# A change to a kernel

A Trainium2 kernel in raw Bass. Each change is traced through the code before it is run; then its result is given, and at the end why.

## The inputs

From the reference program:

~~~python
D_MODEL = 1024
BATCH = 1
SEQ = 512
DEPTH = 1
SSD_EXPAND = 2
SSD_D_INNER = SSD_EXPAND * D_MODEL
SSD_HEAD_DIM = 64
SSD_N_HEADS = SSD_D_INNER // SSD_HEAD_DIM
SSD_N_GROUPS = 4
SSD_D_STATE = 128
SSD_CONV = 4
SSD_CHUNK = 128
SSD_CONV_DIM = SSD_D_INNER + 2 * SSD_N_GROUPS * SSD_D_STATE
ATT_HEAD_DIM = 64
ATT_N_HEADS = D_MODEL // ATT_HEAD_DIM
ATT_N_KV = 4
ATT_WINDOW = 128
ATT_BLOCK = 128
ATT_SCALE = ATT_HEAD_DIM ** -0.5
ROPE_THETA = 500000.0
ROPE_DIM = ATT_HEAD_DIM // 4
MOE_N_GROUPS = 8
MOE_EXPERTS_PER_GROUP = 8
MOE_N_EXPERTS = MOE_N_GROUPS * MOE_EXPERTS_PER_GROUP
MOE_TOP_K = 2
MOE_D_FF = 256
MOE_BLOCK = 128
RMS_EPS = 1e-6
COL_Z = SSD_D_INNER
COL_XBC = SSD_CONV_DIM
COL_DT = SSD_N_HEADS
COL_Q = ATT_N_HEADS * ATT_HEAD_DIM
COL_K = ATT_N_KV * ATT_HEAD_DIM
COL_V = ATT_N_KV * ATT_HEAD_DIM
COL_GATE = D_MODEL
IN_COLS = COL_Z + COL_XBC + COL_DT + COL_Q + COL_K + COL_V + 2 * COL_GATE
DEPTH_2 = 2
N_META = 16
BLOCK_Q = 128
SB_HEADS = 16
EPS = 1e-6
def setup_inputs(seed=0):
    out = dict(first_inputs(seed))
    for name, value in second_inputs(seed + 1).items():
        if name != "x":
            out[name + "_2"] = value
    return out
def setup_inputs(seed=0):
    import zlib
    import numpy as np
    out = dict(_drawn_inputs(seed))
    spreads = {}
    factors = {'ssd_norm_g': 2.845,
     'q_norm_g': 8.0,
     'k_norm_g': 7.701,
     'sinks': 64.0,
     'b_router_group': 4.063,
     'b_router_expert': 4.328,
     'kv_norm_g_2': 2.823,
     'kv_k_norm_g_2': 6.59,
     'b_norm_g_2': 5.737,
     'b_q_norm_g_2': 5.703,
     'b_subln_g_2': 3.027}
    for name, (base, spread) in spreads.items():
        noise = np.random.default_rng([zlib.crc32(name.encode()), seed]).standard_normal(out[name].shape)
        drawn = base * np.exp(spread * noise) if base else spread * noise
        out[name] = __import__('jax').numpy.asarray(drawn.astype(out[name].dtype))
    for name, factor in factors.items():
        out[name] = (out[name] * factor).astype(out[name].dtype)
    return out
~~~

## The kernel

This version passes the check below. Parts that the changes do not touch are left out, as marked.

~~~python
import math
from contextlib import ExitStack
import numpy as np
import concourse.bass as bass
from concourse import mybir
F32 = mybir.dt.float32
F32R = mybir.dt.float32r
I32 = mybir.dt.int32
ACT = mybir.ActivationFunctionType
ALU = mybir.AluOpType
AX = mybir.AxisListType
SET_EXP_LN, SET_TRIG, SET_SILU, SET_SIGMOID = 6, 9, 18, 2
NEG = -1.0e30
T2 = 528
TILES2 = [(0, 128), (128, 256), (256, 384), (384, 512), (512, 528)]
# ... lines 16 to 27 left out
    def up(self, *key):
        self.n += 1
        if key:
            self.at[key] = self.n
        return self.sem, 1
# ... lines 33 to 36 left out
    def to(self, *key):
        return self.sem, self.at[key] if self.counted else 1
    def now(self):
        return self.sem, self.n
class Use:
# ... lines 42 to 50 left out
    def free(self, sig, *key):
        inc = sig.up(*key)
        self.frees[id(sig)] = (sig.sem, sig.n)
        return inc
# ... lines 55 to 63 left out
    def take(self, *key):
        u, j = self.of(*key), self.i % len(self.aps)
        self.i += 1
        u.ap, u.prior, self.latest[j] = self.aps[j], self.latest[j], u
        if self.sems:
            u.sig = self.sems[j]
            u.again()
        return u
    def of(self, *key):
        if key not in self.found:
            self.found[key] = Use(self.aps[0])
        return self.found[key]
# ... lines 76 to 82 left out
        rows, cols = key
# ... lines 84 to 87 left out
class Part:
    def __init__(self, stack, nc, name, n, dt=F32):
        self.t, self.n, self.at = stack.enter_context(nc.sbuf_tensor(name, [128, n], dt)), n, 0
    def take(self, n):
        self.at += n
        assert self.at <= self.n, (self.at, self.n)
        return self.t[:, self.at - n:self.at]
    def tiles(self, k, n):
        return self.take(k * n).rearrange("p (k n) -> p k n", n=n)
    def ring(self, k, n):
        return [self.take(n) for _ in range(k)]
def bc(ap, n):
    return ap.unsqueeze(len(ap.shape)).to_broadcast([*ap.shape, n])
def bmid(ap, n):
    return ap.unsqueeze(1).to_broadcast([ap.shape[0], n, ap.shape[1]])
# ... lines 103 to 115 left out
    for base in (0, 64):
# ... lines 117 to 125 left out
    for base in (0, 8, 64, 72):
# ... lines 127 to 134 left out
    for base in (0, 8, 64, 72):
# ... lines 136 to 145 left out
    def cols(v):
        return np.ascontiguousarray(v.reshape(-1, 128).T)
# ... lines 148 to 164 left out
def build(nc, d, out):
    ctx = ExitStack()
    with ctx:
# ... lines 168 to 172 left out
        def ring(aps, sems=None):
            r = Ring(aps, sems)
            rings.append(r)
            return r
# ... lines 177 to 208 left out
        BR, XR = ring(PB[0:4]), ring(PB[4:8])
        w_sems = [sig(f"w{i}_landed") for i in range(7)]
        R = tiles(8, T2)
        C = {}
# ... lines 213 to 230 left out
        base = top[0]
# ... lines 232 to 237 left out
        XS = tiles(4, 2048)
# ... lines 239 to 350 left out
        t1, t2, t3 = alloc(512), alloc(512), alloc(512)
# ... lines 352 to 460 left out
        X = Stage("xbc")
# ... lines 462 to 490 left out
        def xbc_act(e):
            table(e, SET_SILU)
            for i in range(25):
                piece_hi(e, i + 2)
                if i < 24:
# ... lines 496 to 508 left out
                    e.activation(CS.of(i).ap if i < 16 else xbc_dst(i), a.ap, ACT.Silu,
                                 bias=C["convb"][:, i:i + 1]).then_inc(*a.free(X.act, "silu", i))
# ... lines 511 to 542 left out
        NAC, EAC, DTE, CDC = tiles(4, 32), tiles(4, 32), tiles(4, 32), tiles(4, 32)
# ... lines 544 to 711 left out
        SB = ring([alloc(1024), A[:, rope_top - 1024:rope_top]])
        VEC = ring(bufs(3, 16))
# ... lines 714 to 718 left out
        Z_UNITS = [(a, ti) for a in range(8) for ti in range(4)]
# ... lines 720 to 730 left out
        def cols(i, n):
            return slice(i * n, i * n + n)
# ... lines 733 to 736 left out
        def mix_pe(e):
# ... lines 738 to 741 left out
            for what, i in MIX:
# ... lines 743 to 789 left out
                if what == "a0":
# ... lines 791 to 793 left out
                    for bb in range(2):
# ... lines 795 to 797 left out
                        pr = cols(bb, 64)
# ... lines 799 to 832 left out
                if what == "z":
                    a, ti = Z_UNITS[i]
# ... lines 835 to 848 left out
        def mix_act(e):
            for what, i in MIX:
                if what == "w":
                    piece_hi(e, i)
                if what == "s0":
# ... lines 854 to 857 left out
                    for half in range(2):
                        b = XR.of("decay", i, half)
                        e.wait_ge(*M.pe.to("decay", i, half))
                        for j in range(4):
                            h, jj = g * 8 + half * 4 + j, half * 4 + j
                            e.activation(x.ap[:, cols(jj, 128)], b.ap[:, cols(j, 128)], ACT.Exp,
                                         bias=NAC[:, c, h:h + 1]).then_inc(*b.free(M.act, "decay", i, jj))
                if what == "a0":
                    w = 256 if ATT_UNITS[i][0] else 128
                    q, sv = VEC.of(i), scores(SB.of(i).ap, w)
# ... lines 868 to 889 left out
        def mix_dve(e):
            for what, i in MIX:
# ... lines 892 to 900 left out
                if what == "s1":
                    g, c = SSD_UNITS[i]
                    hs, y = cols(g, 8), XS[:, c, cols(g, 512)]
# ... lines 904 to 929 left out
                if what == "a0":
# ... lines 931 to 935 left out
                    sv = scores(p.ap, w)
# ... lines 937 to 967 left out
                    e.tensor_scalar(z.ap, b.ap[:, 0:256], -80.0, None, ALU.max).then_inc(*ZS.dve.up("low", i))
# ... lines 969 to 974 left out
        def mix_pool(e):
# ... lines 976 to 979 left out
            for what, i in MIX:
                if what == "w":
                    piece_lo(e, i, True)
                if what == "s0":
                    g, c = SSD_UNITS[i]
                    hs, x = cols(g, 8), h8(XS[:, c, cols(g, 512)])
# ... lines 986 to 996 left out
                if what == "a0":
                    w = 256 if ATT_UNITS[i][0] else 128
                    q, sv = VEC.of(i), scores(SB.of(i).ap, w)
                    e.wait_ge(*M.dve.to("inverse", i))
                    e.tensor_tensor(sv, sv, bc(q.ap[:, 8:12], w), ALU.mult).then_inc(*q.free(M.pool, "probs", i))
                if what == "z":
                    a, ti = Z_UNITS[i]
# ... lines 1004 to 1200 left out
        def route_act(e):
# ... lines 1202 to 1220 left out
            e.activation(G8B, G8B, ACT.Exp).then_inc(*E.act.up("groups"))
            e.wait_ge(*E.dve.to("second"))
            e.activation(col(5), col(5), ACT.Exp).then_inc(*E.act.up("second"))
        def route_pe(e):
# ... lines 1225 to 1248 left out
            b, b2 = BR.take("rank"), BR.take("count")
# ... lines 1250 to 1258 left out
        def route_dve(e):
# ... lines 1260 to 1265 left out
            e.tensor_tensor(LG, b.ap[:, 0:288].rearrange("p (c n) -> p c n", n=72), bmid(C["rb"], 4), ALU.add).then_inc(*b.free(E.dve))
            def argfirst(values, n, mx, oh, tmp, idx):
# ... lines 1268 to 1273 left out
                e.tensor_tensor(tmp, oh, bmid(io, 4), ALU.add).then_inc(*E.dve.up())
# ... lines 1275 to 1277 left out
                e.tensor_tensor(oh, bmid(io, 4), bc(idx, n), ALU.is_equal).then_inc(*E.dve.up())
# ... lines 1279 to 1283 left out
            e.tensor_tensor(G8B, gl, bc(col(0), 8), ALU.subtract).then_inc(*E.dve.up("below"))
# ... lines 1285 to 1302 left out
            e.tensor_tensor(col(5), col(4), col(3), ALU.subtract).then_inc(*E.dve.up("second"))
# ... lines 1304 to 1312 left out
            b, b2 = BR.of("rank"), BR.of("count")
            e.wait_ge(*E.pe.to("rank"))
            e.tensor_copy(CNT, b2.ap[:, 0:64]).then_inc(*b2.free(E.dve))
# ... lines 1316 to 1319 left out
            e.tensor_tensor(STR, STR, CNT, ALU.subtract).then_inc(*E.dve.up())
            e.wait_ge(*E.dve.now())
            e.tensor_tensor(E64, b.ap[:, 0:256].rearrange("p (c n) -> p c n", n=64), bmid(STR, 4), ALU.add).then_inc(*b.free(E.dve))
# ... lines 1323 to 1350 left out
        def gather_act(e):
            for t in range(8):
                b = BR.of("gather", t, 1)
                e.wait_ge(*GA.pe.to(t, 1))
                e.activation(XSO[:, t, 512:1024], b.ap[:, :], ACT.Copy).then_inc(*b.free(GA.act, t))
# ... lines 1356 to 1450 left out
        def expert_act(e):
            table(e, SET_SILU)
            e.wait_ge(*E.dve.to("ints"))
            for what, i in EXPERT:
# ... lines 1455 to 1460 left out
                if what == "down":
# ... lines 1462 to 1464 left out
                    e.activation(o.ap[:, 512:1024], b.ap[:, :], ACT.Copy).then_inc(*b.free(F.act, "o", i))
                if what == "out":
                    for q in range(2):
# ... lines 1468 to 1470 left out
                        for j in range(2):
# ... lines 1472 to 1474 left out
                            e.activation(YSO[:, 4 * q:4 * q + 4, at], bv[:, :, cols(j, 64)],
                                         ACT.Copy).then_inc(*b.free(F.act, "y", 2 * i + j, q))
# ... lines 1477 to 1575 left out
        def wide_act(e):
            if not real(e):
                return
            with e.If(many(e)):
                with e.Fori(0, 64) as i:
# ... lines 1581 to 1586 left out
                    for t in range(8):
                        e.activation(YSO[:, t, bass.ds(v, 512)], PB[(t + 4) % 8][:, :], ACT.Copy).then_inc(f_y, 1)
# ... lines 1589 to 1617 left out
        def combine_act(e):
            e.wait_ge(*F.pe.to("oT", 31, 1))
            for s_ in range(8):
                for q in range(2):
                    b = XR.of("yk", s_, q)
                    e.wait_ge(*B.pe.to("yk", s_, q))
                    e.activation(YK[:, s_, cols(q, 512)], b.ap[:, :], ACT.Copy).then_inc(*b.free(B.act, "yk", s_, q))
            for s_ in range(1, 8, 2):
                b = XR.of("pwT", s_)
                e.wait_ge(*B.pe.to("pwT", s_))
                e.activation(PWA[:, s_, :], b.ap[:, :], ACT.Copy).then_inc(*b.free(B.act, "pwT", s_))
# ... lines 1629 to 1658 left out
        KW = ring(KEEP.ring(5, 1024), w_sems[0:5])
# ... lines 1660 to 1665 left out
        plan = []
# ... lines 1667 to 1669 left out
        AT_WAO = len(plan)
        plan += [(wao2, 0, 8, c, 128, None) for c in COLS8]
        MLP_ORDER = [("in", 0), ("in", 1), ("out", 0), ("in", 2), ("out", 1), ("in", 3), ("out", 2), ("out", 3)]
        AT_MLP = [len(plan), 0]
# ... lines 1674 to 1678 left out
        for p in range(4):
            plan += [(wkv, 0, 8, 256 * p + x, 128, C["kvg"]) for x in (0, 128)]
            plan += [(wqb, 0, 8, 256 * p + x, 128, C["bng"]) for x in (0, 128)]
            plan += [(wkv, k0, 4, 1024 + 256 * p, 256, C["kvg"]) for k0 in (0, 4)]
        AT_WBO = len(plan)
        plan += [(wbo, 0, 8, c, 128, None) for c in COLS8]
        AT_MLP[1] = len(plan)
        plan += mlp_plan(1)
        S = Stage("split")
        class Feed:
            def __init__(self):
                rings.append(self)
# ... lines 1691 to 1694 left out
        def split_parts(n):
            view, k0, nk, c0, nc_, gain = plan[n]
# ... lines 1697 to 1700 left out
        def split_sp(e):
            e.wait_ge(*B.dve.to("x2", 7))
            for n in range(len(plan)):
                view, k0, nk, c0, nc_, gain = plan[n]
# ... lines 1705 to 1709 left out
        def split_hi(e, upto):
            while hi_feed.n < min(upto, len(plan)):
                n = hi_feed.n
                hi_feed.n += 1
                u, w, gain, nk = KW.of(n), WS.take(n), plan[n][5], plan[n][2]
                x, hi, lo = split_parts(n)
                for s, v in w.before:
                    e.wait_ge(s, v)
                e.wait_ge(*u.landed())
                if gain is None:
                    e.activation(hi, x, ACT.Copy).then_inc(*S.act.up("hi", n))
                else:
                    k0 = plan[n][1]
# ... lines 1723 to 1729 stand in the diff
                n = feed.n
                feed.n += 1
                if on_dve(n) != dve:
                    continue
                u, gain, nk, k0 = KW.of(n), plan[n][5], plan[n][2], plan[n][1]
                x, hi, lo = split_parts(n)
                e.wait_ge(*S.act.to("hi", n))
                if gain is None:
                    e.tensor_tensor(lo, x, whole(hi), ALU.subtract).then_inc(*u.free(sig_, "lo", n))
                else:
                    for k in range(nk):
                        e.scalar_tensor_tensor(out=lo[:, k, :], in0=x[:, k, :], scalar=gain[:, k0 + k:k0 + k + 1],
                                               in1=whole(hi[:, k, :]), op0=ALU.mult, op1=ALU.subtract).then_inc(*u.free(sig_, "lo", n))
        def split_done(n):
            return (S.dve if on_dve(n) else S.pool).to("lo", n)
        program.append((None, None, None, None, split_sp))
        def linear_pe(e, Z, n, key, splits, ready=None):
            u = WS.of(n)
            x, hi, lo = split_parts(n)
            bs = [BR.take(*key, h) for h in range(len(splits))]
# ... lines 1750 to 1753 left out
            for k in range(8):
# ... lines 1755 to 1757 left out
                for b, (n0, n1) in zip(bs, splits):
# ... lines 1759 to 1762 left out
            m.then_inc(*u.free(Z.pe, *key))
        def norm_stage(Z, gains, splits, SQ, RS, XB, ready):
            def pe(e):
                for h, (n0, n1) in enumerate(splits):
# ... lines 1767 to 1778 left out
            def act(e):
# ... lines 1780 to 1782 left out
                for h, (n0, n1) in enumerate(splits):
# ... lines 1784 to 1791 left out
                    e.activation(t[:, 0:n], b.ap[:, 0:n], ACT.Ln, bias=C["eps"], scale=1.0 / 1024).then_inc(*b.free(Z.act))
                    e.wait_ge(*Z.act.now())
                    e.activation(t[:, 0:n], t[:, 0:n], ACT.Exp, scale=-0.5).then_inc(*Z.act.up("rs", h))
                for k in range(8):
                    for h, (n0, n1) in enumerate(splits):
                        x = XB.of(h, k)
                        e.wait_ge(*Z.dve.to("x", h, k))
                        e.activation(HH[:, k, n0:n1], x.ap[:, 0:n1 - n0], ACT.Copy).then_inc(*Z.act.up("hi", h, k))
            def dve(e):
                for s, v in ready():
                    e.wait_ge(s, v)
                for h, (n0, n1) in enumerate(splits):
# ... lines 1804 to 1809 left out
                for k in range(8):
                    for h, (n0, n1) in enumerate(splits):
# ... lines 1812 to 1814 left out
                        e.wait_ge(*Z.act.to("rs", h))
                        if gains is None:
                            e.tensor_tensor(x.ap[:, 0:n], R[:, k, n0:n1], t[:, 0:n], ALU.mult).then_inc(*Z.dve.up("x", h, k))
                        else:
                            e.scalar_tensor_tensor(out=x.ap[:, 0:n], in0=R[:, k, n0:n1], scalar=gains[:, k:k + 1], in1=t[:, 0:n],
                                                   op0=ALU.mult, op1=ALU.mult).then_inc(*Z.dve.up("x", h, k))
            def pool(e):
                for k in range(8):
                    for h, (n0, n1) in enumerate(splits):
                        x = XB.of(h, k)
                        e.wait_ge(*Z.act.to("hi", h, k))
                        e.tensor_tensor(HL[:, k, n0:n1], x.ap[:, 0:n1 - n0], whole(HH[:, k, n0:n1]), ALU.subtract).then_inc(*x.free(Z.pool, "lo", h, k))
            return pe, act, dve, pool
# ... lines 1828 to 1834 stand in the diff
        NA1 = Stage("norma")
        SQA, RSA, XBA = ring(P.ring(2, 264)), P.ring(2, 264), ring(P.ring(3, 264))
        MT = P.take(1024)
        d_cs2, d_meta = sig("cs2_landed"), sig("meta_landed")
        norma = norm_stage(NA1, C["ang"], HALVES2, SQA, RSA, XBA, lambda: [NA1.dve.to("meta")])
        def norma_sp(e):
            e.wait_ge(*B.dve.to("x2", 7))
            e.dma_start(CS2, d["cs2"]).then_inc(*d_cs2.land(0))
            e.dma_start(MT[0:16, :], d["meta_tokens_2"]).then_inc(*d_meta.land(0))
        def norma_pe(e):
            b = BR.take("meta")
            for s, v in b.before:
                e.wait_ge(s, v)
            e.wait_ge(*d_meta.to(0))
            for k in range(8):
                m = e.transpose(b.ap[:, k * 16:k * 16 + 16], MT[0:16, cols(k, 128)], C["ident"][0:16, 0:16])
            m.then_inc(*NA1.pe.up("meta"))
            norma[0](e)
        def norma_act(e):
            table(e, SET_EXP_LN)
            norma[1](e)
        def norma_dve(e):
            b = BR.of("meta")
            e.wait_ge(*NA1.pe.to("meta"))
            e.tensor_copy(R[:, :, 0:16], b.ap[:, 0:128].rearrange("p (k n) -> p k n", n=16)).then_inc(*b.free(NA1.dve, "meta"))
            norma[2](e)
# ... lines 1861 to 1886 stand in the diff
            for what, i in ATTA:
                if what == "lin":
                    p, j = i
                    n = atta_weights(p, j)
                    if j < 4:
# ... lines 1892 to 1898 stand in the diff
                        e.wait_ge(*split_done(n))
                        e.wait_ge(*split_done(n + 1))
                        ws = [split_parts(n), split_parts(n + 1)]
                        o = b.ap[0:t1 - t0, 0:256]
                        for k in range(8):
                            x, hi, lo = ws[k // 4]
                            e.matmul(o, HH[:, k, t0:t1], hi[:, k % 4, :], start=k == 0, stop=False, skip_group_check=True)
                            e.matmul(o, HH[:, k, t0:t1], lo[:, k % 4, :], start=False, stop=False, skip_group_check=True)
# ... lines 1907 to 1952 stand in the diff
                    p, j = i
                    split_hi(e, atta_weights(p, j) + (2 if j < 4 else 3))
                    if j < 4:
                        b = BR.of("qk", p, j, 0)
                        O_, scale = (QS, 0.125) if j < 2 else (KS, 1.0)
# ... lines 1958 to 1989 stand in the diff
                    p, j = i
                    split_lo(e, atta_weights(p, j) + (2 if j < 4 else 3), True)
                    if j < 4:
                        b = BR.of("qk", p, j, 1)
                        O_, scale = (QS, 0.125) if j < 2 else (KS, 1.0)
# ... lines 1995 to 2035 stand in the diff
        def outa_pe(e):
# ... lines 2037 to 2044 stand in the diff
                split_hi(e, n + 2)
        def outa_pool(e):
            for k in range(0, 8, 2):
                e.wait_ge(*OA.act.to("hi", k))
                e.tensor_tensor(HL[:, k, :], OS[:, k, :], whole(HH[:, k, :]), ALU.subtract).then_inc(*OA.pool.up("lo", k))
            split_lo(e, AT_WAO + 9, False)
        def outa_dve(e):
            for k in range(1, 8, 2):
                e.wait_ge(*OA.act.to("hi", k))
                e.tensor_tensor(HL[:, k, :], OS[:, k, :], whole(HH[:, k, :]), ALU.subtract).then_inc(*OA.dve.up("lo", k))
            for i, n in WAO:
                split_lo(e, n + 2, True)
                e.wait_ge(*OA.pe.to("oa", i))
                for h, (n0, n1) in enumerate(HALVES2):
                    b, r = BR.of("oa", i, h), R[:, i, n0:n1]
                    e.tensor_tensor(r, r, b.ap[:, 0:n1 - n0], ALU.add).then_inc(*b.free(OA.dve, "x", i))
        program.append((outa_pe, outa_act, outa_dve, outa_pool, None))
        def mlp_stage(layer, splits, before):
            mine = ExitStack()
            Fp = Part(mine, nc, f"hidden{layer}", 32 * T2, F32R)
            Pm = Part(mine, nc, f"mlp{layer}", 4 * 512 + 5 * 512)
            HB_ = [(Fp.tiles(8, T2), Fp.tiles(8, T2)) for _ in range(2)]
            SQ, RS, five = ring(Pm.ring(2, 512)), Pm.ring(2, 512), Pm.ring(5, 512)
            XB, RX = ring(five), ring(five)
# ... lines 2069 to 2071 left out
            order = [(f, q, i, AT_MLP[layer] + 8 * j + i) for j, (f, q) in enumerate(MLP_ORDER) for i in range(8)]
# ... lines 2073 to 2096 left out
            def act(e):
                nrm[1](e)
                for f, q, i, n in order:
                    split_hi(e, n + 2)
                    if f == "in":
# ... lines 2102 to 2105 left out
                        for h, (n0, n1) in enumerate(splits):
# ... lines 2107 to 2111 left out
                            e.activation(yh[:, i, n0:n1], x.ap[:, 0:n1 - n0], ACT.Copy).then_inc(*Z.act.up("hi", q, i, h))
# ... lines 2113 to 2127 left out
            def pool(e):
                nrm[3](e)
                for f, q, i, n in order:
                    split_lo(e, n + 2, False)
                    if f == "in":
                        yh, yl = HB_[q % 2]
                        for h, (n0, n1) in enumerate(splits):
                            x = RX.of(q, i, h)
                            e.wait_ge(*Z.act.to("hi", q, i, h))
                            e.tensor_tensor(yl[:, i, n0:n1], x.ap[:, 0:n1 - n0], whole(yh[:, i, n0:n1]),
                                            ALU.subtract).then_inc(*x.free(Z.pool, "lo", q, i, h))
# ... lines 2139 to 2143 left out
        stack = ExitStack()
        P = Part(stack, nc, "attention2", 16 * T2 + 8 * T2 + 5 * 1024 + 12 * 264 + 3 * 2 * T2 + 1280 + 24 + 16)
# ... lines 2146 to 2156 left out
        def normb_act(e):
            e.wait_ge(*NB.dve.to("lam"))
            e.activation(sm[:, 0:2], sm[:, 0:2], ACT.Exp).then_inc(*NB.act.up("lam"))
            normb[1](e)
        def normb_dve(e):
# ... lines 2162 to 2167 left out
            e.tensor_tensor(NLAM, sm[:, 1:2], sm[:, 0:1], ALU.subtract).then_inc(*NB.dve.up())
# ... lines 2169 to 2173 left out
        P.at = o
# ... lines 2175 to 2178 left out
        for step in range(36):
# ... lines 2180 to 2193 left out
        def attb_pe(e):
            for what, i in ATTB:
                if what == "lin":
# ... lines 2197 to 2200 left out
                    else:
                        ti = j - 4
                        t0, t1 = TILES2[ti]
# ... lines 2204 to 2215 left out
                        m.then_inc(*WS.of(n).free(PD.pe, "v", p, ti))
# ... lines 2217 to 2231 left out
                if what == "c0":
# ... lines 2233 to 2237 left out
                    for a in range(2):
                        pr = cols(a, 64)
# ... lines 2240 to 2274 left out
        def attb_act(e):
            for what, i in ATTB:
                if what == "lin":
                    p, j = i
                    split_hi(e, attb_weights(p, j) + (2 if j < 4 else 3))
                    if j < 4:
                        for h in range(2):
# ... lines 2282 to 2285 left out
                            e.activation(x.ap, b.ap[:, 0:264], ACT.Copy).then_inc(*PD.act.up("cp", p, j, h))
                            e.activation(q.ap, b.ap[:, 0:264], ACT.Square).then_inc(*b.free(PD.act, "sq", p, j, h))
                    elif j % 2:
                        b, r = BR.of("vb", p, j - 4), ksize(j - 4)
                        e.wait_ge(*PD.pe.to("v", p, j - 4))
                        e.activation(VD[0:r, j - 4, cols(p, 256)], b.ap[0:r, 0:256], ACT.Copy).then_inc(*b.free(PD.act, "v", p, j - 4))
                    if 0 <= j - 1 < 4:
                        for h in range(2):
                            b, q = XR.of("blkb", p, j - 1, h), HQ2.of(p, j - 1, h)
                            e.wait_ge(*PD.pe.to("blk", p, j - 1, h))
                            e.activation(q.ap, b.ap[:, 0:264], ACT.Ln, bias=C["eps"]).then_inc(*b.free(PD.act))
                            e.wait_ge(*PD.act.now())
                            e.activation(q.ap, q.ap, ACT.Exp, scale=-0.5).then_inc(*PD.act.up("rs", p, j - 1, h))
                if what == "c0":
# ... lines 2300 to 2303 left out
                    for h, (k0, k1) in enumerate(spans):
                        b = XR.of("score", i, 0, h)
                        e.wait_ge(*DA2.pe.to("score", i, 0, h))
                        e.activation(x.ap[:, k0:k1], b.ap[:, 0:k1 - k0], ACT.Copy, scale=0.125).then_inc(*b.free(DA2.act, "scores", i))
                    v = VCD.of(i).ap
                    e.wait_ge(*DA2.dve.to("max", i))
                    for a in range(2):
                        y = x.ap[:, a * T2:a * T2 + kl]
                        e.activation(y, y, ACT.Exp, bias=v[:, 2 + a:3 + a], accum_out=v[:, 4 + a:5 + a]).then_inc(*DA2.act.up("exp", i))
                if what == "c1":
# ... lines 2314 to 2317 left out
                    for g, ks in enumerate(groups(q)):
# ... lines 2319 to 2321 left out
                        if full:
                            e.activation(w.ap[:, 0:full], b.ap[:, 0:full], ACT.Copy).then_inc(*b.free(DA2.act, "turned", i))
                        if ks[-1] == q + 1:
                            e.activation(w.ap[0:16, cols(q + 1, 128)], b.ap[0:16, full:full + 128], ACT.Copy).then_inc(*b.free(DA2.act, "turned", i))
                if what == "c3" and i % 4 == 3:
# ... lines 2327 to 2331 left out
                    e.activation(x, OD[:, hh, 16:T2], ACT.Square).then_inc(*DA2.act.up("sq", i))
                    b = BR.of("headnorm", i)
                    e.wait_ge(*DA2.pe.to("sum", i))
                    e.activation(y, b.ap[:, :], ACT.Ln, bias=C["eps"], scale=1.0 / 128).then_inc(*b.free(DA2.act))
                    e.wait_ge(*DA2.act.now())
                    e.activation(y, y, ACT.Exp, scale=-0.5).then_inc(*DA2.act.up("rs", i))
        def attb_dve(e):
            for what, i in ATTB:
# ... lines 2340 to 2362 left out
                if what == "c0":
# ... lines 2364 to 2368 left out
                    for h, (k0, k1) in enumerate(spans):
                        b = XR.of("score", i, 1, h)
                        e.wait_ge(*DA2.pe.to("score", i, 1, h))
                        e.tensor_scalar(x[:, T2 + k0:T2 + k1], b.ap[:, 0:k1 - k0], 0.125, None, ALU.mult).then_inc(*b.free(DA2.dve))
# ... lines 2373 to 2376 left out
                    e.tensor_tensor(dg, dg, bmid(C["amask"][:, 128:256], 2), ALU.add).then_inc(*DA2.dve.up())
# ... lines 2378 to 2412 left out
        def outb_act(e):
            e.wait_ge(*DA2.dve.to("head", 7))
            for k in range(8):
                e.activation(HH[:, k, 16:T2], OD[:, k, 16:T2], ACT.Copy).then_inc(*OB_.act.up("hi", k))
            for i, n in WBO:
                split_hi(e, n + 2)
        def outb_pool(e):
            for k in range(8):
                e.wait_ge(*OB_.act.to("hi", k))
                e.tensor_tensor(HL[:, k, 16:T2], OD[:, k, 16:T2], whole(HH[:, k, 16:T2]), ALU.subtract).then_inc(*OB_.pool.up("lo", k))
# ... lines 2423 to 2445 left out
        def result_act(e):
            for c in range(4):
                b = BR.of("result", c, 1)
                e.wait_ge(*FIN.pe.to(c, 1))
                e.activation(OUT[:, c, 512:1024], b.ap[:, :], ACT.Copy).then_inc(*b.free(FIN.act, c))
# ... lines 2451 to 2506 left out
~~~

## The check

Each version is built for the chip and then run in the instruction-level simulator with its race detector on. The run must end, and the outputs must be finite and agree with the reference within bounds. A version can fail by a data race, a semaphore race, a deadlock, NaN or inf, wrong values, a read of memory that it has not written, or a refusal by the build. The simulator fills memory that was never written with NaN and refuses most reads of bytes that still belong to an earlier tile.

## Change 1, to the kernel above

~~~diff
--- before.py
+++ after.py
@@ -1723,7 +1723,7 @@
                     for k in range(nk):
                         e.activation(hi[:, k, :], x[:, k, :], ACT.Copy, scale=gain[:, k0 + k:k0 + k + 1]).then_inc(*S.act.up("hi", n))
         def on_dve(n):
-            return plan[n][5] is not None or n < AT_MLP[0]
+            return plan[n][5] is not None or AT_WAO <= n < AT_MLP[0]
         def split_lo(e, upto, dve):
             feed, sig_ = (lo_feed_dve, S.dve) if dve else (lo_feed_pool, S.pool)
             while feed.n < min(upto, len(plan)):
@@ -1828,7 +1828,7 @@
         def normed(Z, splits):
             return lambda k: [Z.pool.to("lo", h, k) for h in range(len(splits))]
         stack = ExitStack()
-        P = Part(stack, nc, "attention", 16 * T2 + 8 * T2 + 5 * 1024 + 8 * 512)
+        P = Part(stack, nc, "attention", 16 * T2 + 8 * T2 + 5 * 1024 + 8 * T2 + 2 * 1280)
         QS, KS, OS = P.tiles(8, T2), P.tiles(8, T2), P.tiles(8, T2)
         VS = P.tiles(5, 1024)
         o = P.at
@@ -1861,26 +1861,45 @@
         program.insert(-1, (None, None, None, None, norma_sp))
         program.append((norma_pe, norma_act, norma_dve, norma[3], None))
         P.at = o
-        EB, WB = ring(P.ring(4, 512)), ring(P.ring(4, 512))
+        EB, WB = ring(P.ring(4, 2 * T2)), ring(P.ring(2, 1280))
         SA = Stage("stick")
         PA = Stage("qkva")
+        TILESA = [(0, 16), (16, 144), (144, 272), (272, 400), (400, T2)]
         def ksize(k):
             return TILES2[k][1] - TILES2[k][0]
-        def areas(i, tq):
-            return [(128, 0, (i + 1) * tq)] if i < 4 else [(128, 0, 4 * tq), (16, 4 * tq, 5 * tq)]
         STICK = []
         for p in range(4):
-            STICK += [([hp], i, par) for hp in (2 * p, 2 * p + 1) for i in range(4) for par in range(2)]
-            STICK += [([2 * p, 2 * p + 1], 4, par) for par in range(2)]
+            STICK += [([2 * p, 2 * p + 1], 0)] + [([hp], t) for hp in (2 * p, 2 * p + 1) for t in range(1, 5)]
         ATTA = [("lin", (0, j)) for j in range(9)]
-        for step in range(75):
-            ATTA += [(f, step - lag) for f, lag in (("b2", 3), ("b1", 2), ("b0", 0)) if 0 <= step - lag < 72]
-            p, n = step // 18, step % 18
-            if n % 2 and p < 3:
-                ATTA.append(("lin", (p + 1, n // 2)))
+        for step in range(39):
+            ATTA += [(f, step - lag) for f, lag in (("z", 0), ("sv", 3)) if 0 <= step - lag < 36]
+            if step < 27:
+                ATTA.append(("lin", (step // 9 + 1, step % 9)))
+            if 0 <= step - 2 < 36:
+                ATTA.append(("t", step - 2))
         def stick(i):
-            hps, q, par = STICK[i]
-            return hps, q, par, ksize(q), ksize(q) * len(hps)
+            hps, t = STICK[i]
+            return [(hp, par) for hp in hps for par in range(2)], t, slice(*TILESA[t]), TILESA[t][1]
+        def lanes(i):
+            hs, t, qs, n = stick(i)
+            x = EB.of(i).ap
+            return x[0:16, 0:64].rearrange("p (a n) -> p a n", n=16) if t == 0 else x.rearrange("p (a n) -> p a n", n=T2)[:, :, 0:n]
+        def scored(i):
+            hs, t, qs, n = stick(i)
+            if t == 0:
+                return [(a, slice(0, 16), XR.of("z", i, a % 2), cols(a // 2, 16)) for a in range(4)]
+            if t < 4:
+                return [(a, slice(0, n), XR.of("z", i, a), slice(0, n)) for a in range(2)]
+            zm, (z0, z1) = BR.of("zm", i), [XR.of("z", i, a) for a in range(2)]
+            return [(0, slice(0, 16), zm, cols(0, 16)), (0, slice(16, n), z0, slice(0, 512)),
+                    (1, slice(16, n), z1, slice(0, 512)), (1, slice(0, 16), zm, cols(1, 16))]
+        def weights_of(i):
+            hs, t, qs, n = stick(i)
+            w = WB.of(i).ap
+            if t == 0:
+                return None, w[0:16, 512:576].rearrange("p (a n) -> p a n", n=16)
+            w = w.rearrange("p (a n) -> p a n", n=640)
+            return w[:, :, 0:128 * t], w[0:16, :, 512:640]
         def atta_weights(p, j):
             return 6 * p + min(j, 4)
         def atta_pe(e):
@@ -1892,7 +1911,7 @@
                         linear_pe(e, PA, n, ("qk", p, j), HALVES2, normed(NA1, HALVES2) if p == j == 0 else None)
                     else:
                         ti = j - 4
-                        t0, t1 = TILES2[ti]
+                        t0, t1 = TILESA[ti]
                         b = BR.take("va", p, ti)
                         for s, v in b.before:
                             e.wait_ge(s, v)
@@ -1907,46 +1926,57 @@
                             m = e.matmul(o, HL[:, k, t0:t1], hi[:, k % 4, :], start=False, stop=k == 7, skip_group_check=True)
                         m.then_inc(*WS.of(n).free(PA.pe, "v", p, ti))
                         WS.of(n + 1).frees.update(WS.of(n).frees)
-                if what == "b0":
-                    hps, q, par, w, tq = stick(i)
-                    pr = cols(par, 64)
-                    b = XR.take("stick", i)
+                if what == "z":
+                    hs, t, qs, n = stick(i)
+                    if i % 9 == 0:
+                        e.wait_ge(*PA.act.to("v", i // 9, 3))
+                        e.wait_ge(*PA.dve.to("v", i // 9, 4))
+                    for a in range(2):
+                        b = XR.take("z", i, a)
+                        for s, v in b.before:
+                            e.wait_ge(s, v)
+                    if t == 4:
+                        b = BR.take("zm", i)
+                        for s, v in b.before:
+                            e.wait_ge(s, v)
+                    for j, (a, ks, b, c) in enumerate(scored(i)):
+                        hp, par = hs[a]
+                        pr = cols(par, 64)
+                        if t == 4 and j == 3:
+                            e.wait_ge(*SA.pe.to("zm", i))
+                        m = e.matmul(b.ap[0:qs.stop - qs.start, c], QS[pr, hp, qs], KS[pr, hp, ks], start=True, stop=True, skip_group_check=True)
+                        if t == 4 and j == 0:
+                            m.then_inc(*SA.pe.up("zm", i))
+                    m.then_inc(*SA.pe.up("z", i))
+                if what == "t":
+                    hs, t, qs, n = stick(i)
+                    x, r = lanes(i), qs.stop - qs.start
+                    e.wait_ge(*SA.dve.to("log", i))
+                    for a in range(2 if t else 0):
+                        b = BR.take("wT", i, a)
+                        for s, v in b.before:
+                            e.wait_ge(s, v)
+                        for k in range(1, t + 1):
+                            m = e.transpose(b.ap[:, cols(k - 1, 128)], x[:, a, slice(*TILESA[k])], C["ident"])
+                        m.then_inc(*SA.pe.up("wT", i, a))
+                    b = BR.take("wTm", i)
                     for s, v in b.before:
                         e.wait_ge(s, v)
-                    if i % 18 == 0:
-                        e.wait_ge(*PA.act.to("v", i // 18, 3))
-                        e.wait_ge(*PA.dve.to("v", i // 18, 4))
-                    for k in range(q + 1):
-                        for x, hp in enumerate(hps):
-                            m = e.matmul(b.ap[0:ksize(k), k * tq + x * w:k * tq + x * w + w], KS[pr, hp, TILES2[k][0]:TILES2[k][1]],
-                                         QS[pr, hp, TILES2[q][0]:TILES2[q][1]], start=k == 0 and x == 0, stop=False, skip_group_check=True)
-                    m.then_inc(*SA.pe.up("z", i))
-                if what == "b1":
-                    hps, q, par, w, tq = stick(i)
-                    b, x = XR.of("stick", i), EB.of(i)
-                    e.wait_ge(*SA.dve.to("keep", i))
-                    e.wait_ge(*SA.pool.to("keep", i))
-                    for j in range(q + 1):
-                        r, c = ksize(j), cols(j, tq)
-                        if j > 0:
-                            e.matmul(b.ap[:, 0:j * tq].rearrange("p (k n) -> p k n", n=tq), C["negones"][0:r, :],
-                                     bmid(x.ap[0:r, c], j), start=False, stop=False, skip_group_check=True)
-                        m = e.matmul(b.ap[0:r, c], C["negfrom"][0:r, 0:r], x.ap[0:r, c], start=False, stop=j == q, skip_group_check=True)
-                    m.then_inc(*x.free(SA.pe, "after", i))
-                if what == "b2" and STICK[i][2] == 1:
-                    hps, q, par, w, tq = stick(i)
-                    b = XR.take("sv", i)
-                    for s, v in b.before:
-                        e.wait_ge(s, v)
-                    for par in range(2):
-                        wb = WB.of(i - 1 + par)
-                        e.wait_ge(*SA.pool.to("w", i - 1 + par))
-                        for x, hp in enumerate(hps):
-                            for k in range(q + 1):
-                                r = ksize(k)
-                                m = e.matmul(b.ap[cols(par, 64), x * w:x * w + w], VS[0:r, k, (2 * hp + par) * 64:(2 * hp + par) * 64 + 64],
-                                             wb.ap[0:r, k * tq + x * w:k * tq + x * w + w], start=k == 0, stop=k == q, skip_group_check=True)
-                        m.then_inc(*wb.free(SA.pe, "out", i, par))
+                    for a in range(len(hs)):
+                        m = e.transpose(b.ap[0:16, cols(a, r)], x[:, a, 0:16], C["ident"][0:r, 0:r])
+                    m.then_inc(*EB.of(i).free(SA.pe, "wTm", i))
+                if what == "sv":
+                    hs, t, qs, n = stick(i)
+                    real_, meta = weights_of(i)
+                    b, r = BR.of("wTm", i), qs.stop - qs.start
+                    e.wait_ge(*SA.pool.to("w", i))
+                    for k in range(t + 1):
+                        for a, (hp, par) in enumerate(hs):
+                            o = b.ap[cols(par, 64), 256 + a // 2 * r:256 + a // 2 * r + r]
+                            v = VS[0:16 if k == 0 else 128, k, (2 * hp + par) * 64:(2 * hp + par) * 64 + 64]
+                            m = e.matmul(o, v, meta[:, a, :] if k == 0 else real_[:, a, cols(k - 1, 128)], start=k == 0, stop=k == t,
+                                         skip_group_check=True)
+                    m.then_inc(*WB.of(i).free(SA.pe, "sv", i))
         def atta_act(e):
             for what, i in ATTA:
                 if what == "lin":
@@ -1958,32 +1988,45 @@
                         e.wait_ge(*PA.pe.to("qk", p, j))
                         e.activation(O_[:, 2 * p + j % 2, 0:264], b.ap[:, 0:264], ACT.Copy, scale=scale).then_inc(*b.free(PA.act))
                     elif j % 2:
-                        b, r = BR.of("va", p, j - 4), ksize(j - 4)
+                        b, r = BR.of("va", p, j - 4), TILESA[j - 4][1] - TILESA[j - 4][0]
                         e.wait_ge(*PA.pe.to("v", p, j - 4))
                         e.activation(VS[0:r, j - 4, cols(p, 256)], b.ap[0:r, 0:256], ACT.Copy).then_inc(*b.free(PA.act, "v", p, j - 4))
-                if what == "b0":
-                    hps, q, par, w, tq = stick(i)
-                    for n, (r, a, z) in enumerate(areas(q, tq)):
-                        x = EB.of(i).ap[0:r, a:z]
-                        e.wait_ge(*SA.dve.to("low", i, n))
-                        e.activation(x, x, ACT.Exp).then_inc(*SA.act.up())
-                        e.wait_ge(*SA.act.now())
-                        e.activation(x, x, ACT.Ln, bias=C["one"][0:r, :]).then_inc(*SA.act.up("soft", i, n))
-                if what == "b1":
-                    hps, q, par, w, tq = stick(i)
-                    b, wb = XR.of("stick", i), WB.take(i)
-                    for s, v in wb.before:
+                if what == "z":
+                    x = lanes(i)
+                    e.wait_ge(*SA.dve.to("low", i))
+                    e.activation(x, x, ACT.Exp).then_inc(*SA.act.up())
+                    e.wait_ge(*SA.act.now())
+                    e.activation(x, x, ACT.Ln, bias=C["one"][0:x.shape[0], :]).then_inc(*SA.act.up("soft", i))
+                if what == "t":
+                    hs, t, qs, n = stick(i)
+                    u = WB.take(i)
+                    real_, meta = weights_of(i)
+                    for s, v in u.before:
                         e.wait_ge(s, v)
-                    e.wait_ge(*SA.pe.to("after", i))
-                    for r, a, z in areas(q, tq):
-                        e.activation(wb.ap[0:r, a:z], b.ap[0:r, a:z], ACT.Exp).then_inc(*b.free(SA.act, "w", i))
-                if what == "b2" and STICK[i][2] == 1:
-                    hps, q, par, w, tq = stick(i)
-                    if q % 2 == 0:
-                        b = XR.of("sv", i)
-                        e.wait_ge(*SA.pe.to("out", i, 1))
-                        e.activation(OS[:, hps[0]:hps[-1] + 1, TILES2[q][0]:TILES2[q][1]],
-                                     b.ap[:, 0:tq].rearrange("p (a n) -> p a n", n=w), ACT.Copy).then_inc(*b.free(SA.act, "out", i))
+                    for a in range(2 if t else 0):
+                        b = BR.of("wT", i, a)
+                        e.wait_ge(*SA.pe.to("wT", i, a))
+                        e.activation(real_[:, a, :], b.ap[:, 0:128 * t], ACT.Exp).then_inc(*b.free(SA.act))
+                    b, r = BR.of("wTm", i), qs.stop - qs.start
+                    e.wait_ge(*SA.pe.to("wTm", i))
+                    e.activation(meta, b.ap[0:16, 0:len(hs) * r].rearrange("p (a n) -> p a n", n=r), ACT.Exp).then_inc(*SA.act.up("w", i))
+                if what == "sv":
+                    hs, t, qs, n = stick(i)
+                    b, r = BR.of("wTm", i), qs.stop - qs.start
+                    e.wait_ge(*SA.pe.to("sv", i))
+                    e.activation(OS[:, hs[0][0]:hs[-1][0] + 1, qs], b.ap[:, 256:256 + len(hs) // 2 * r].rearrange("p (a n) -> p a n", n=r),
+                                 ACT.Copy).then_inc(*b.free(SA.act, "out", i))
+        def stick_sums(e, i):
+            hs, t, qs, n = stick(i)
+            x = lanes(i)
+            e.wait_ge(*SA.pool.to("keep", i))
+            for a in range(len(hs)):
+                y = x[:, a, ::-1]
+                e.tensor_tensor_scan(y, y, y, 0.0, ALU.add, ALU.max).then_inc(*SA.dve.up())
+            e.wait_ge(*SA.dve.now())
+            for a, ks, b, c in scored(i):
+                y = x[:, a, ks]
+                e.tensor_tensor(y, b.ap[0:y.shape[0], c], y, ALU.subtract).then_inc(*b.free(SA.dve, "log", i))
         def atta_dve(e):
             for what, i in ATTA:
                 if what == "lin":
@@ -1995,41 +2038,43 @@
                         e.wait_ge(*PA.pe.to("qk", p, j))
                         e.tensor_scalar(O_[:, 2 * p + j % 2, 264:528], b.ap[:, 0:264], scale, None, ALU.mult).then_inc(*b.free(PA.dve))
                     elif j % 2 == 0:
-                        b, r = BR.of("va", p, j - 4), ksize(j - 4)
+                        b, r = BR.of("va", p, j - 4), TILESA[j - 4][1] - TILESA[j - 4][0]
                         e.wait_ge(*PA.pe.to("v", p, j - 4))
                         e.tensor_copy(VS[0:r, j - 4, cols(p, 256)], b.ap[0:r, 0:256]).then_inc(*b.free(PA.dve, "v", p, j - 4))
-                if what == "b0":
-                    hps, q, par, w, tq = stick(i)
-                    b, x = XR.of("stick", i), EB.take(i)
-                    for s, v in x.before:
+                if what == "z":
+                    u = EB.take(i)
+                    x = lanes(i)
+                    for s, v in u.before:
                         e.wait_ge(s, v)
                     e.wait_ge(*SA.pe.to("z", i))
-                    for n, (r, a, z) in enumerate(areas(q, tq)):
-                        e.tensor_scalar(x.ap[0:r, a:z], b.ap[0:r, a:z], 40.0, None, ALU.min).then_inc(*SA.dve.up("low", i, n))
-                        e.wait_ge(*SA.act.to("soft", i, n))
-                        e.tensor_tensor(x.ap[0:r, a:z], x.ap[0:r, a:z], b.ap[0:r, a:z], ALU.max).then_inc(*SA.dve.up("keep", i))
-                if what == "b2" and STICK[i][2] == 1:
-                    hps, q, par, w, tq = stick(i)
-                    if q % 2:
-                        b = XR.of("sv", i)
-                        e.wait_ge(*SA.pe.to("out", i, 1))
-                        e.tensor_copy(OS[:, hps[0]:hps[-1] + 1, TILES2[q][0]:TILES2[q][1]],
-                                      b.ap[:, 0:tq].rearrange("p (a n) -> p a n", n=w)).then_inc(*b.free(SA.dve, "out", i))
-        def causal(e, x, i, key):
-            hps, q, par, w, tq = stick(i)
-            y, pattern = x[0:w, q * tq:q * tq + tq], [[1, w]]
-            if tq > w:
-                y, pattern = y.rearrange("p (a n) -> p a n", n=w), [[0, tq // w], [1, w]]
-            e.affine_select(out=y, in_=y, compare_op=ALU.is_gt, fill=0.0, base=0, pattern=pattern,
-                            channel_multiplier=-1).then_inc(*SA.pool.up(key, i))
+                    for a, ks, b, c in scored(i):
+                        y = x[:, a, ks]
+                        e.tensor_scalar(y, b.ap[0:y.shape[0], c], 40.0, None, ALU.min).then_inc(*SA.dve.up("low", i))
+                    if i > 0:
+                        stick_sums(e, i - 1)
+                    e.wait_ge(*SA.act.to("soft", i))
+                    for a, ks, b, c in scored(i):
+                        y = x[:, a, ks]
+                        e.tensor_tensor(y, y, b.ap[0:y.shape[0], c], ALU.max).then_inc(*SA.dve.up("keep", i))
+                    if i == 35:
+                        stick_sums(e, i)
         def atta_pool(e):
             for what, i in ATTA:
-                if what == "b0":
+                if what == "lin":
+                    split_lo(e, atta_weights(*i) + (2 if i[1] < 4 else 3), False)
+                if what == "z":
+                    hs, t, qs, n = stick(i)
+                    y, r = lanes(i)[:, :, qs], qs.stop - qs.start
                     e.wait_ge(*SA.dve.to("keep", i))
-                    causal(e, EB.of(i).ap, i, "keep")
-                if what == "b1":
+                    e.affine_select(out=y, in_=y, compare_op=ALU.is_gt, fill=0.0, base=0, pattern=[[0, len(hs)], [-1, r]],
+                                    channel_multiplier=1).then_inc(*SA.pool.up("keep", i))
+                if what == "t":
+                    hs, t, qs, n = stick(i)
+                    real_, meta = weights_of(i)
+                    y, r = meta if t == 0 else real_[:, :, cols(t - 1, 128)], qs.stop - qs.start
                     e.wait_ge(*SA.act.to("w", i))
-                    causal(e, WB.of(i).ap, i, "w")
+                    e.affine_select(out=y, in_=y, compare_op=ALU.is_gt, fill=0.0, base=0, pattern=[[0, len(hs)], [1, r]],
+                                    channel_multiplier=-1).then_inc(*SA.pool.up("w", i))
         program.append((atta_pe, atta_act, atta_dve, atta_pool, None))
         OA = Stage("outa")
         WAO = [(i, AT_WAO + i) for i in range(8)]
@@ -2037,8 +2082,7 @@
             for i, n in WAO:
                 linear_pe(e, OA, n, ("oa", i), HALVES2, (lambda k: [(OA.dve if k % 2 else OA.pool).to("lo", k)]) if i == 0 else None)
         def outa_act(e):
-            e.wait_ge(*SA.act.to("out", 71))
-            e.wait_ge(*SA.dve.to("out", 69))
+            e.wait_ge(*SA.act.to("out", 35))
             for k in range(8):
                 e.activation(HH[:, k, :], OS[:, k, :], ACT.Copy).then_inc(*OA.act.up("hi", k))
             for i, n in WAO:
~~~

### Trace

**Step 1. Hunks in order.**
- `on_dve`: entries n below AT_WAO without a gain have their `lo` split moved from DVE (`S.dve`) to Pool (`S.pool`).
- Part "attention": the tail grows from 8*512 to 8*T2 + 2*1280 words.
- EB becomes 4 x 1056 words and WB 2 x 1280. `TILESA`, the new `STICK` (36 units) and `ATTA` (39 steps) appear, with `lanes`, `scored`, `weights_of`.
- PE value projection: VS is tiled by TILESA.
- PE `z`, `t`, `sv` replace `b0`, `b1`, `b2`. XR holds `z`; BR holds `zm`, `wT`, `wTm`.
- ACT: Exp/Ln on lanes, Exp into WB, copy into OS.
- DVE: min, scans, log, max. `stick_sums(i - 1)` runs inside `z(i)`.
- Pool: split_lo, and two masks.
- outa_act: one wait on `"out", 35`.

**Step 2. Split moved to Pool.** `atta_weights` gives n = 6p + min(j, 4), so 0 to 23 belong to attention. DVE's feed skips them by `if on_dve(n) != dve: continue`. Pool now calls `split_lo(e, atta_weights(*i) + ..., False)` in `lin`. The first trip has upto 2, entries 0 and 1; the last has upto 6*3+4+3 = 25. That also touches entry 24, which is on DVE and is skipped. `split_done(n)` uses the same `on_dve`, so PE waits on the engine that does the work.

**Step 3. Space.** EB 4*1056 = 4224 plus WB 2*1280 = 2560 is 6784, equal to 8*528 + 2560. The Part is then 12672 + 5120 + 6784 = 24576 words. The later "attention2" Part is 12672 + 5120 + 3168 + 3168 + 1280 + 40 = 25448 words, which is larger. The lines that place both are left out, but the new size stays under one that already fits.

**Step 4. Masks and scan.** Unit 1 has t=1, qs=16:144, n=144. Queries lie on partitions and keys along the row. The keep mask is p - f > 0 on columns 16:144, and the fill is 0. The scan computes max(state + y, y) over nonnegative values, backwards, which gives the sum from key k to the end. Log is z minus that. After the transpose the mask is f - p > 0 with keys on partitions. Both are strict, as in the removed `causal`. The last unit has n=528 and qs=400:528, with the same algebra.

**Step 5. Row tiles in one bank.** par 0 reads rows 0 to 63 and par 1 rows 64 to 127. The Trainium skill's PSUM page says that two TensorE writes from different row tiles into one bank collide. At t=0 the bank is `a % 2`, which equals par; at t=1..3 it is one bank per a. At t=4 both heads write `zm`, but the second follows `e.wait_ge(*SA.pe.to("zm", i))`. That wait separates them.

**Step 6. Accumulation in the wTm bank.** At k=0 head 0 starts on partitions 0:64 and head 1 on 64:128, which are different quadrants, so neither start clears the other's bits. ACT has read `meta` before `sv` writes, since Pool's "w" follows ACT's "w". For t=0 every group is a single matmul at 256:288. Columns 0:256 hold `meta`, so nothing overlaps.

**Step 7. XR reuse.** `z(i)` takes two of four banks, so it waits for `z(i-2)` to be freed by "log" i-2. DVE does that inside `z(i-1)`, which needs only PE `z(i-1)`. The ring advances.

**Step 8. BR reuse, start of the question.** BR has four banks: `BR, XR = ring(PB[0:4]), ring(PB[4:8])`. `j = self.i % len(self.aps)` makes the fourth take after a given one return to its bank. Who frees `zm`? Only `e.tensor_tensor(y, b.ap[...], y, ALU.subtract).then_inc(*b.free(SA.dve, "log", i))` in `stick_sums(i)`. For i < 35, DVE calls this in `z(i+1)`, after `e.wait_ge(*SA.pe.to("z", i))` with i+1 in place of i. So `zm(i)` is free only once PE has issued and finished `z(i+1)`. How many BR takes does PE make before that?

**Step 9. Early steps by hand.** STICK[0] is t=0, and STICK[1..4] are t=1,2,3,4. Steps 0 to 3 take no `zm`. PE at step 4 follows ATTA: `z(4)`, `sv(1)`, `lin (1,4)`, `t(2)`.
- `z(4)`, t=4: `BR.take("zm", 4)`, called take T.
- `sv(1)`: uses `BR.of`, no take.
- `lin (1,4)`: j=4, `BR.take("va", 1, 0)`, T+1.
- `t(2)`, t=2: `BR.take("wT", 2, 0)`, T+2, then `("wT", 2, 1)`, T+3, then `("wTm", 2)`, T+4.

T+4 is the bank of take T. PE executes `for s, v in b.before: e.wait_ge(s, v)` before the wTm transposes. The body of `before` is in left-out lines, while `take` sets `u.prior` to the bank's latest use and `free` records the semaphore and count in `frees`. So the wait is for "log" 4.

**Step 10. DVE side.** DVE at step 4 does `low(4)`, `stick_sums(3)`, `keep(4)`, then the `lin (1,4)` copy of `va`, which PE has already produced. Its next item that matters is `z(5)`, where `e.wait_ge(*SA.pe.to("z", 5))` precedes `stick_sums(4)`. PE's `z(5)` stands behind the wTm wait of `t(2)` in PE's own stream. PE waits for log 4, log 4 waits for PE z 5, and z 5 is behind PE. No other engine increments `SA.dve` or `SA.pe`.

**Step 11. Could the count be off?** A step without `lin` (27 and later) gives zm, wT0, wT1, wTm, so wTm is T+3 and clear; the units at steps 31 and later would run. Step 8 repeats the trap: zm(8), va(1,4), then `t(6)` with t=2 takes three. Step 4 has `step < 27` true and j = 4, so the `va` take is present. The cycle depends on no timing.

**Step 12. Remaining places.** `wTm(i)` is held until `sv(i)`, with at most one take (a `zm`) before it, so it adds no cycle. WB has two buffers: `t(i)` at step i+2 needs `sv(i-2)`, issued at step i+1. EB has four: `z(i)` needs `t(i-4)` at step i-2. The outa wait on "out" 35 covers every copy, since all are on ACT.

**Step 13. Weighing.** The arithmetic, masks, row tiles and space hold as printed. The BR cycle at step 4 is met on every schedule: `zm(4)` is released only after `z(5)`, yet its bank is wanted by `wTm` of unit 2 before `z(5)`. The remaining doubt is the unseen text of `before`. The forecast is a deadlock.

Verdict before the run: it deadlocks (chance of passing: 6 in 100).

### Result

The version deadlocked.

~~~text
DeadlockException: Deadlock detected!
simulate(): machine quiescent with 36 timeline(s) still parked — deadlock:
  core 0 I-21238: parked on SemWait { wait: SyncWait { sync_type: semaphore, id: 186, ant_name: Some("stick_pe"), wait_mode: sem_ge_imm, wait_value: Some(16), wait_reg: None }, receive_overhead_ns: 7 }
  core 0 I-27383: parked on SemWait { wait: SyncWait { sync_type: semaphore, id: 186, ant_name: Some("stick_pe"), wait_mode: sem_ge_imm, wait_value: Some(15), wait_reg: None }, receive_overhead_ns: 8 }
[cut]
~~~

## Trying a fix

Steps 8 to 10 found it: on `stick_pe`, 15 is `wTm(2)`, which ACT awaits, and 16 is `z(5)`, which DVE awaits before log 4. The message is cut before PE's wait. Log must follow its own `keep` for every `t == 4` unit, without needing another bank.

~~~diff
--- before.py
+++ after.py
@@ -2051,5 +2051,5 @@
                         y = x[:, a, ks]
                         e.tensor_scalar(y, b.ap[0:y.shape[0], c], 40.0, None, ALU.min).then_inc(*SA.dve.up("low", i))
-                    if i > 0:
+                    if i > 0 and STICK[i - 1][1] < 4:
                         stick_sums(e, i - 1)
                     e.wait_ge(*SA.act.to("soft", i))
@@ -2057,5 +2057,5 @@
                         y = x[:, a, ks]
                         e.tensor_tensor(y, y, b.ap[0:y.shape[0], c], ALU.max).then_inc(*SA.dve.up("keep", i))
-                    if i == 35:
+                    if STICK[i][1] == 4:
                         stick_sums(e, i)
         def atta_pool(e):
~~~

DVE now logs a `t == 4` unit inside its own `z`, so `zm(4)` is freed without `z(5)`. The new wait is for Pool's keep mask of that unit, behind Pool's `t(i - 3)`, which needs only work PE issued one step before. Each unit is still summed once, unit 35 included. The takes of BR and XR in later steps then close no cycle. A race or wrong values that the deadlock hid remain possible, but the arithmetic traces cleanly. Chance of passing: 84 in 100.

The patched version passed the check.

The run confirms the cause; the patched version was not run on a chip. The patch cures the fault. It gives up, for `t == 4` units, the overlap of Pool's mask with DVE's `low` of the next unit. "needs only work PE issued one step before" is false: in `lin`, Pool also awaits `S.act.to("hi", n)`, behind `u.landed()`. "Log must follow its own `keep` for every `t == 4` unit" is too strong. The units at steps 31 and 35 have no `lin` and did not meet this cycle, and another order, not run, is `stick_sums(e, i - 1)` before `e.wait_ge(*SA.pe.to("z", i))`: it also frees `zm(4)` without `z(5)`.

## Why change 1 failed

The rule comes from the code: a wait whose only increment stands behind it is never met. Before the change these lines were safe because attention took from BR only in `lin`, and ACT or DVE freed those banks in the same item. The scores lay in XR, where ACT's Exp of `b1` freed them. The same waits would hang a chip (not run).

The trace in hindsight. The forecast was right. Step 9 decided it, with step 10 closing the cycle. Step 7 is false in "which needs only PE `z(i-1)`": before the subtract, DVE also waits for EB's `u.before` and `e.wait_ge(*SA.pool.to("keep", i))` of unit i-2. Those waits are met in that span, so its conclusion stands. Steps 8 and 9 rested on the left-out body of `before`; the results support that reading. Step 3 left the placement of the Parts open. In the failing version PE stops in step 4, so the masks and output copies of later units never ran and no output was compared. The patched version ran them all, and its outputs passed.

To carry over. When a use of a ring is freed in a later loop item than the one that takes it, count the takes from that ring that the producer makes after this one and before it signals the item that the freeing engine waits for, in each kind of step. A count, without the first take, that reaches the ring's size closes a cycle.
